# A change to a kernel

A Trainium2 kernel in raw Bass. Each change is traced through the code before it is run; then its result is given, and at the end why.

## The inputs

From the reference program:

~~~python
D_MODEL = 1024
BATCH = 1
SEQ = 2048
DEPTH = 2
N_META = 16
BLOCK = 128
ROPE_THETA = 10000.0
NORM_EPS = 1e-6
NEG_INF = -1e30
A_HEADS = 16
A_KV_HEADS = 2
A_HEAD_DIM = D_MODEL // A_HEADS
A_GROUP = A_HEADS // A_KV_HEADS
A_WINDOW = 128
A_Q_W = A_HEADS * A_HEAD_DIM
A_KV_W = A_KV_HEADS * A_HEAD_DIM
A_QKV = A_Q_W + 2 * A_KV_W
B_HEADS = 16
B_NOPE = 64
B_ROPE = 32
B_V = 64
B_Q_RANK = D_MODEL // 4
B_KV_RANK = D_MODEL // 8
B_IN = B_Q_RANK + B_KV_RANK + B_ROPE
N_GROUPS = 4
EXPERTS_PER_GROUP = 8
N_EXPERTS = N_GROUPS * EXPERTS_PER_GROUP
TOP_K = 2
D_EXPERT = D_MODEL // 4
MOE_BLOCK = 128
N_A_LAYERS = (DEPTH + 1) // 2
N_B_LAYERS = DEPTH // 2
kernel_name = "hybrid_swa_sink_mla_hier_moe_meta"
_drawn_inputs = setup_inputs
def setup_inputs(seed: int = 0) -> dict:
    key = jax.random.key(seed)
    ks = iter(jax.random.split(key, 32))
    f32 = jnp.float32
    def nrm(shape):
        return jax.random.normal(next(ks), shape, f32)
    def dense(shape, fan_in):
        return nrm(shape) * (fan_in ** -0.5)
    def gain(shape):
        return 1.0 + 0.02 * nrm(shape)
    return {
        "x": nrm((BATCH, SEQ, D_MODEL)),
        "meta_tokens": nrm((N_META, D_MODEL)),
        "attn_norm": gain((DEPTH, D_MODEL)),
        "ffn_norm": gain((DEPTH, D_MODEL)),
        "final_norm": gain((D_MODEL,)),
        "a_w_qkv": dense((N_A_LAYERS, D_MODEL, A_QKV), D_MODEL),
        "a_b_qkv": 0.02 * nrm((N_A_LAYERS, A_QKV)),
        "a_sinks": 0.5 * nrm((N_A_LAYERS, A_HEADS)),
        "a_w_o": dense((N_A_LAYERS, A_Q_W, D_MODEL), A_Q_W),
        "a_b_o": 0.02 * nrm((N_A_LAYERS, D_MODEL)),
        "b_w_in": dense((N_B_LAYERS, D_MODEL, B_IN), D_MODEL),
        "b_q_norm": gain((N_B_LAYERS, B_Q_RANK)),
        "b_kv_norm": gain((N_B_LAYERS, B_KV_RANK)),
        "b_w_uq": dense((N_B_LAYERS, B_Q_RANK, B_HEADS * (B_NOPE + B_ROPE)), B_Q_RANK),
        "b_w_ukv": dense((N_B_LAYERS, B_KV_RANK, B_HEADS * (B_NOPE + B_V)), B_KV_RANK),
        "b_w_o": dense((N_B_LAYERS, B_HEADS * B_V, D_MODEL), B_HEADS * B_V),
        "moe_w_group": dense((DEPTH, D_MODEL, N_GROUPS), D_MODEL),
        "moe_b_group": 0.01 * nrm((DEPTH, N_GROUPS)),
        "moe_w_router": dense((DEPTH, D_MODEL, N_EXPERTS), D_MODEL),
        "moe_b_router": 0.01 * nrm((DEPTH, N_EXPERTS)),
        "moe_w_gate": dense((DEPTH, N_EXPERTS, D_MODEL, D_EXPERT), D_MODEL),
        "moe_w_up": dense((DEPTH, N_EXPERTS, D_MODEL, D_EXPERT), D_MODEL),
        "moe_w_down": dense((DEPTH, N_EXPERTS, D_EXPERT, D_MODEL), D_EXPERT),
    }
def setup_inputs(seed=0):
    import zlib
    import numpy as np
    out = dict(_drawn_inputs(seed))
    spreads = {}
    factors = {'final_norm': 2.877,
     'a_sinks': 6.854,
     'b_q_norm': 5.696,
     'b_kv_norm': 6.176,
     'moe_b_group': 3.599}
    for name, (base, spread) in spreads.items():
        noise = np.random.default_rng([zlib.crc32(name.encode()), seed]).standard_normal(out[name].shape)
        drawn = base * np.exp(spread * noise) if base else spread * noise
        out[name] = __import__('jax').numpy.asarray(drawn.astype(out[name].dtype))
    for name, factor in factors.items():
        out[name] = (out[name] * factor).astype(out[name].dtype)
    return out
~~~

## The kernel

This version passes the check below. Parts that the changes do not touch are left out, as marked.

~~~python
import math
from contextlib import ExitStack
import concourse.bass as bass
import numpy as np
from concourse import mybir
F32 = mybir.dt.float32
F32R = mybir.dt.float32r
BF16 = mybir.dt.bfloat16
I32 = mybir.dt.int32
U32 = mybir.dt.uint32
ALU = mybir.AluOpType
ACT = mybir.ActivationFunctionType
AX = mybir.AxisListType
P = 128
D = 1024
DC = D // P
SEQ = 2048
META = 16
NT = 1 + SEQ // P
ROWS = NT * P
EPS = 1e-6
MASKED = -1e30
HEADS, HD = 16, 64
QW, KVW = HEADS * HD, 2 * HD
# ... lines 25 to 30 left out
B_SCALE = QD ** -0.5
KEYS = META + SEQ
GROUPS, PER, EXPERTS = 4, 8, 32
FE = D // 4
FC = FE // P
CAP = 160
OVER = -(-(KEYS - CAP) // P)
# ... lines 38 to 43 stand in the diff
    def back(self, k):
        return At(self.turn, self.c - k, self.unroll)
    @property
    def n(self):
        return self.c if self.turn is None else self.turn * self.unroll + self.c
    def live(self, total=NT):
        return self.turn is not None or 0 <= self.c < total
    def after(self, k):
        return self.turn is not None or self.c >= k
# ... lines 53 to 56 left out
    def uses(self):
        return self.c // 2 if self.turn is None else self.turn * (self.unroll // 2) + self.c // 2
# ... lines 59 to 62 left out
    def uses4(self):
        return self.c // 4 if self.turn is None else self.turn + self.c // 4
    def count(self, per, more):
        return self.n * per + more
def over_steps(eng, first, last, loop_from, loop_to, body, unroll=2):
    for c in range(first, loop_from):
        body(At(None, c))
    if loop_to > loop_from:
        with eng.Fori(0, (loop_to - loop_from) // unroll) as turn:
            for k in range(unroll):
                body(At(turn, loop_from + k, unroll))
# ... lines 74 to 82 left out
    def sb(self, name, shape, dt=F32):
        return self.ctx.enter_context(self.nc.sbuf_tensor(f"{self.tag}_{name}", shape, dt))
    def ps(self, name, shape, dt=F32):
        return self.ctx.enter_context(self.nc.psum_tensor(f"{self.tag}_{name}", shape, dt))
    def sem(self, name):
        self.taken.append(self.nc.alloc_semaphore(f"{self.tag}_{name}"))
        return self.taken[-1]
    def sems(self, name, k):
        return [self.sem(f"{name}{i}") for i in range(k)]
def rows(t, i):
    if i.turn is None:
        return t[i.c * P:(i.c + 1) * P, :]
    return t[0:t.shape[0] // P * P, :].rearrange("(t p) d -> t p d", p=P)[bass.ds(i.n, 1), :, :].rearrange("a p d -> (a p) d")
def tile_at(i):
    return slice(i.c, i.c + 1) if i.turn is None else bass.ds(i.n, 1)
def bcast(vec, n):
    return vec.rearrange("(a n) -> a n", a=1).to_broadcast([P, n])
def attention_a(nc, io, dram):
    with ExitStack() as ctx:
        s = Space(nc, ctx, "aa")
        PAIRS = HEADS // 2
        NP = NT * PAIRS
# ... lines 105 to 127 left out
        v = s.sb("v", [P, NT, KVW])
# ... lines 129 to 149 left out
        consts, early = s.sem("consts"), s.sem("early")
# ... lines 151 to 186 left out
        with nc.Block() as block:
            @block.sync
            def _(sp):
# ... lines 190 to 213 left out
                sp.dma_start(bqkv[:, :], bcast(io["a_b_qkv"][0, :], QKV)).then_inc(consts, 16)
                sp.dma_start(sinks[:, :], bcast(io["a_sinks"][0, :], HEADS)).then_inc(consts, 16)
                sp.dma_start(mask[:, :, :], io["mask_a"].rearrange("(t p) k -> p t k", p=P)).then_inc(consts, 16)
# ... lines 217 to 220 left out
                for k in range(4):
                    for g in range(2):
                        at = META * (2 * k + g)
                        sp.dma_start(vmeta[at:at + META, k, HD * g:HD * g + HD], v[0:META, 0, HD * g:HD * g + HD]).then_inc(vm_ready, 16)
# ... lines 225 to 231 left out
                for b in range(2):
                    sp.wait_ge(o_out[b], 16 * ((NT + 1 - b) // 2))
            @block.gpsimd
            def _(pool):
# ... lines 236 to 240 left out
                pool.wait_ge(consts, 16 * NCONST)
# ... lines 242 to 261 left out
                for n in range(NT):
# ... lines 263 to 270 left out
                    nc.gpsimd.tensor_tensor(qr[:, 0:QW].rearrange("p (h g d) -> p g h d", g=2, d=HD),
                                            qk[:, n % 2, 0:QW].rearrange("p (g h d) -> p g h d", g=2, d=HD),
                                            rot[:, 0:QW].rearrange("p (g h d) -> p g h d", g=2, d=HD), ALU.add).then_inc(roped, 1)
# ... lines 274 to 363 left out
            def _(dve):
                def low(n, b):
                    dve.wait_ge(x_high, 2 * n + 1 + b)
                    nc.vector.tensor_tensor(x_lo[:, 4 * b:4 * b + 4, :].rearrange("p c t -> p (c t)"), PRJ[:, :],
                                            x_hi[:, 4 * b:4 * b + 4, :].rearrange("p c t -> p (c t)").bitcast(F32), ALU.subtract).then_inc(x_split, 1)
                def add(n, g):
# ... lines 370 to 397 left out
                def normalise(H):
# ... lines 399 to 403 left out
                    nc.vector.tensor_tensor(oT[:, n % 2, 512 * b:512 * b + 512], O[:, :], rb[:, H % 2, :], ALU.mult).then_inc(o_ready, 1)
# ... lines 405 to 407 left out
                for c in range(DC):
                    dve.wait_ge(w_high, c + 1)
                    nc.vector.scalar_tensor_tensor(out=w_lo[:, c, :], in0=staged[c % NS], scalar=gcol[:, c:c + 1],
                                                   in1=w_hi[:, c, :].bitcast(F32), op0=ALU.mult, op1=ALU.subtract).then_inc(w_split, 1)
                dve.wait_ge(consts, 16 * NCONST)
# ... lines 413 to 420 left out
                for q in range(NP + 4):
# ... lines 422 to 424 left out
                    if q < NP:
# ... lines 426 to 435 left out
                        if i == 3:
                            dve.drain()
                            nc.vector.tensor_tensor(sarg[:, H % 2, :], psinks[:, 8 * (H % 2):8 * (H % 2) + 8], negmax[:, H % 2, :], ALU.add).then_inc(sink_in, 1)
# ... lines 439 to 574 left out
def project_and_route(nc, io, dram, keep, layer):
    with ExitStack() as ctx:
        s = Space(nc, ctx, f"pr{layer}")
        first = layer == 0
# ... lines 579 to 587 left out
        iota = s.sb("iota", [P, EXPERTS])
# ... lines 589 to 631 left out
        consts = s.sem("consts")
# ... lines 633 to 663 left out
        with nc.Block() as block:
            @block.sync
            def _(sp):
                sp.dma_start(o[:, 0, :], dram["oT"][0:P, :]).then_inc(o_in[0], 16)
                for c in range(DC):
                    if c >= 4:
                        sp.wait_ge(w_split, c - 3)
                    if first:
                        for g in range(2):
                            at = QW // 2 * g + HD * c
                            sp.dma_start(wo[HD * g:HD * g + HD, c % 4, :], io["a_w_o"][0, at:at + HD, :]).then_inc(w_in[c % 4], 16)
                    else:
                        sp.dma_start(wo[:, c % 4, :], io["b_w_o"][0, P * c:P * c + P, :]).then_inc(w_in[c % 4], 16)
                    if c == 3:
                        sp.dma_start(gain[:, :], bcast(io["ffn_norm"][layer, :], D)).then_inc(consts, 16)
                        sp.dma_start(ident[:, :], io["ident"]).then_inc(consts, 16)
                        sp.dma_start(iota[:, :], io["iota"]).then_inc(consts, 16)
                        sp.dma_start(info[:, :, :], io["info"].rearrange("(t p) a -> p t a", p=P)).then_inc(consts, 16)
                        sp.dma_start(base[:, :], io["base"]).then_inc(consts, 16)
                        sp.dma_start(tri[:, :], io["ones_tri"]).then_inc(consts, 16)
                        sp.dma_start(wr[:, :, 0:GROUPS], io["moe_w_group"][layer, :, :].rearrange("(c p) n -> p c n", p=P)).then_inc(consts, 16)
                        sp.dma_start(wr[:, :, GROUPS:NL], io["moe_w_router"][layer, :, :].rearrange("(c p) n -> p c n", p=P)).then_inc(consts, 16)
                sp.wait_ge(zeroed, 1)
                sp.dma_start(dram["slot"].rearrange("(p n) a -> p n a", p=P), free[:, :, :]).then_inc(cleared, 16)
                if first:
                    sp.dma_start(bo[:, :], bcast(io["a_b_o"][0, :], D)).then_inc(consts, 16)
# ... lines 690 to 692 left out
                sp.dma_start(br[:, 0:GROUPS], bcast(io["moe_b_group"][layer, :], GROUPS)).then_inc(keep["bias_in"], 16)
                sp.dma_start(br[:, GROUPS:NL], bcast(io["moe_b_router"][layer, :], EXPERTS)).then_inc(keep["bias_in"], 16)
# ... lines 695 to 719 left out
                for b in range(2):
                    sp.wait_ge(h_out[b], 16 * ((NT + 1 - b) // 2))
                    sp.wait_ge(xn_out[b], 16 * ((NT + 1 - b) // 2))
            @block.gpsimd
            def _(pool):
# ... lines 725 to 732 left out
                pool.wait_ge(consts, 16 * NCONST)
# ... lines 734 to 736 left out
                def bias(i):
                    pool.wait_ge(res_in[i.slot], (i.uses + 1) * 16)
                    nc.gpsimd.tensor_tensor(res[:, i.slot, :], res[:, i.slot, :], bo[:, :], ALU.add).then_inc(biased, 1)
# ... lines 740 to 758 left out
                for b in range(2):
                    pool.wait_ge(scattered[b], 32 * ((NT + 1 - b) // 2))
            @block.scalar
            def _(act):
# ... lines 763 to 771 left out
                for c in range(DC):
                    act.wait_ge(w_in[c % 4], 16 * (2 if first else 1) * (c // 4 + 1))
# ... lines 774 to 797 left out
            def _(dve):
# ... lines 799 to 809 left out
                dve.wait_ge(consts, 16 * NCONST)
                dve.wait_ge(keep["bias_in"], 32 * (layer + 1))
                dve.wait_ge(zeroed, 2)
                def route(j):
# ... lines 814 to 848 left out
                    nc.vector.tensor_tensor(both[:, j.slot, :], hot[:, j.slot, 0, :], hot[:, j.slot, 1, :], ALU.add).then_inc(chosen, 1)
# ... lines 850 to 855 left out
                    nc.vector.tensor_scalar(keep["weights"][:, tile_at(j), :].rearrange("p a k -> p (a k)"), eexp[:, :], esum[:, :], None, ALU.mult)
                    dve.drain().then_inc(weighed, 1)
                def place_tile(j):
# ... lines 859 to 862 left out
                    nc.vector.tensor_tensor(place[:, :], RK[:, 0:EXPERTS], run[:, :], ALU.add)
                    nc.vector.tensor_copy(rowi[:, j.slot, :, :].rearrange("p k a -> p (k a)"), about[:, 3:7])
                    dve.drain()
                    for k in range(2):
                        nc.vector.tensor_tensor_reduce(out=junk[:, :], in0=hot[:, j.slot, k, :], in1=place[:, :], scale=1.0, scalar=0.0,
                                                       op0=ALU.mult, op1=ALU.add, accum_out=dest[:, k:k + 1])
                        dve.drain()
                    nc.vector.tensor_tensor(run[:, :], run[:, :], RK[:, EXPERTS:2 * EXPERTS], ALU.add)
                    nc.vector.tensor_tensor(desti[:, j.slot, :], dest[:, :], about[:, 1:3], ALU.add)
                    dve.drain()
                    dve.drain().then_inc(placed, 1)
                def step(i):
                    j = i.back(1)
                    if j.live():
# ... lines 877 to 879 left out
                        nc.vector.scalar_tensor_tensor(out=xn[:, j.slot, :], in0=h[:, j.slot, :], scalar=rstd[:, j.slot:j.slot + 1],
                                                       in1=gain[:, :], op0=ALU.mult, op1=ALU.mult).then_inc(xn_ready, 1)
# ... lines 882 to 885 left out
                    if i.live():
                        for b in range(2):
                            dve.wait_ge(projected, i.count(2, 1 + b))
                            if b == 0:
                                if first:
# ... lines 891 to 895 left out
                            nc.vector.tensor_tensor(h[:, i.slot, 512 * b:512 * b + 512], PR[:, b, :], res[:, i.slot, 512 * b:512 * b + 512],
                                                    ALU.add).then_inc(h_ready, 1)
                    if i.back(2).live():
                        place_tile(i.back(2))
                over_steps(dve, 0, 2 + NT, 4, NT - 1, step)
                nc.vector.tensor_tensor(cnt[:, 0:EXPERTS], run[:, :], base[:, :], ALU.subtract)
                dve.drain()
                nc.vector.tensor_scalar(junk[:, :], cnt[:, 0:EXPERTS], -float(CAP), 0.0, ALU.add, ALU.max)
                dve.drain()
                nc.vector.reduce_sum(cnt[:, EXPERTS:EXPERTS + 1], junk[:, :], AX.X)
                dve.drain()
                nc.vector.tensor_copy(keep["counts"][:, :], cnt[:, :])
                dve.drain()
            @block.tensor
            def _(pe):
# ... lines 911 to 917 left out
                def products(i, b, c):
                    w = slice(512 * b, 512 * b + 512)
# ... lines 920 to 929 left out
                pe.wait_ge(consts, 16 * NCONST)
# ... lines 931 to 958 left out
                over_steps(pe, 1, 2 + NT, 4, NT - 1, step)
def experts(nc, io, dram, keep, layer):
    with ExitStack() as ctx:
        s = Space(nc, ctx, f"ex{layer}")
        REST = CAP - P
        QN = P // REST
# ... lines 965 to 970 stand in the diff
        wd_hi, wd_lo = s.sb("wd_hi", [P, FC, D], F32R), s.sb("wd_lo", [P, FC, D], F32R)
        slot = s.sb("slot", [P, 4, 2, 2], I32)
        grow = s.sb("grow", [P, 4, 2], I32)
        prow = s.sb("prow", [P, 4, 2], I32)
        x = s.sb("x", [P, 4, D])
        xr = s.sb("xr", [P, 4, QD4])
        xT = s.sb("xT", [P, 2, DC, CAP])
        act_g = s.sb("act_g", [P, 2, FC, CAP])
        h = s.sb("h", [P, 2, FC, CAP])
# ... lines 980 to 986 left out
        consts = s.sem("consts")
# ... lines 988 to 1005 left out
        slots = dram["slot"][0:EXPERTS * STRIDE, :].rearrange("(e r) a -> e r a", r=STRIDE)
        xn_parts = dram["xn"].rearrange("r (j d) -> (r j) d", j=QN)
        y_parts = dram["y"].rearrange("r (j d) -> (r j) d", j=QN)
        def pick(t, e):
            return t[e.c] if e.turn is None else t[bass.ds(e.n, 1)].rearrange("a p n -> (a p) n")
        def pick3(t, e):
            return t[e.c] if e.turn is None else t[bass.ds(e.n, 1)].rearrange("a p c n -> (a p) c n")
        with nc.Block() as block:
            @block.sync
# ... lines 1015 to 1020 stand in the diff
                    sp.dma_start(slot[:, e.slot4, 0, :], pick(slots[:, 0:P, :], e)).then_inc(slot_in[e.slot4], 16)
                    for j in range(QN):
                        sp.dma_start(slot[REST * j:REST * j + REST, e.slot4, 1, :], pick(slots[:, P:CAP, :], e)).then_inc(slot_in[e.slot4], 16)
                def step(e):
                    if e.c == 0:
                        slots_of(e)
# ... lines 1027 to 1029 left out
                    if e.live(EXPERTS):
                        if e.after(4):
                            sp.wait_ge(gated, e.back(4).count(1, 1))
                        sp.dma_start(wg[:, e.slot4, :, :],
                                     pick3(io["moe_w_gate"][layer].rearrange("e (c p) f -> e p c f", p=P), e)).then_inc(gu_in[e.slot4], 16)
                        sp.dma_start(wu[:, e.slot4, :, :],
                                     pick3(io["moe_w_up"][layer].rearrange("e (c p) f -> e p c f", p=P), e)).then_inc(gu_in[e.slot4], 16)
                    f = e.back(1)
                    if f.live(EXPERTS):
                        if f.after(4):
                            sp.wait_ge(downed, f.back(4).count(3, 3))
                        sp.dma_start(wd[:, f.slot4, :, :],
                                     pick3(io["moe_w_down"][layer].rearrange("e (c p) f -> e p c f", p=P), f)).then_inc(d_in[f.slot4], 16)
                over_steps(sp, 0, 1 + EXPERTS, 6, EXPERTS - 2, step, unroll=4)
            @block.gpsimd
            def _(pool):
                def gather(e):
# ... lines 1047 to 1050 left out
                    pool.indirect_dma_start(x[:, e.slot4, :], None, dram["xn"],
                                            bass.IndirectOffsetOnAxis(ap=grow[:, e.slot4, 0:1], axis=0)).then_inc(x_in[e.slot4], 16)
                    pool.indirect_dma_start(xr[:, e.slot4, :], None, xn_parts,
                                            bass.IndirectOffsetOnAxis(ap=grow[:, e.slot4, 1:2], axis=0)).then_inc(x_in[e.slot4], 16)
                def step(e):
# ... lines 1056 to 1061 left out
                    if f.live(EXPERTS):
# ... lines 1063 to 1066 left out
                        pool.indirect_dma_start(dram["y"], bass.IndirectOffsetOnAxis(ap=prow[:, f.slot4, 0:1], axis=0),
                                                y[:, f.slot, :], None, bounds_check=2 * ROWS - 1, oob_is_err=False).then_inc(y_out[f.slot], 16)
                        pool.indirect_dma_start(y_parts, bass.IndirectOffsetOnAxis(ap=prow[:, f.slot4, 1:2], axis=0),
# ... lines 1070 to 1074 left out
            def _(act):
                def step(e):
                    if e.live(EXPERTS):
# ... lines 1078 to 1080 left out
                        nc.scalar.copy(xT[:, e.slot, :, P:CAP].rearrange("p (j k) t -> p k j t", k=DC // QN),
# ... lines 1082 to 1088 left out
                    if f.live(EXPERTS):
# ... lines 1090 to 1092 left out
                        nc.scalar.activation(act_g[:, f.slot, :, :].rearrange("p c t -> p (c t)"), G[:, f.slot, 0:FC * CAP], ACT.Silu).then_inc(silued, 1)
                    if g.live(EXPERTS):
                        if g.after(2):
                            act.wait_ge(y_out[g.slot], g.uses * 32)
                        act.wait_ge(downed, g.count(3, 1))
                        nc.scalar.copy(y[:, g.slot, 0:512], Y[:, g.c % 2, :]).then_inc(y_act, 1)
                        act.wait_ge(downed, g.count(3, 3))
                        nc.scalar.copy(yr[:, g.slot, :], Y[:, g.c % 2, 0:QD4]).then_inc(y_act, 1)
                over_steps(act, 0, 2 + EXPERTS, 4, EXPERTS, step, unroll=4)
            @block.vector
# ... lines 1103 to 1109 stand in the diff
                        dve.wait_ge(x_in[e.slot4], e.uses4 * 32)
                    nc.vector.tensor_scalar(grow[:, e.slot4, 1:2], slot[:, e.slot4, 1, 0:1], float(QN), quarter[:, :], ALU.mult, ALU.add)
                    nc.vector.tensor_copy(grow[:, e.slot4, 0:1], slot[:, e.slot4, 0, 0:1])
                    dve.drain().then_inc(sources, 1)
                def find_places(e):
                    if e.after(4):
                        dve.wait_ge(y_out[e.slot], (e.uses - 1) * 32)
# ... lines 1117 to 1123 stand in the diff
                        find_places(e)
                    if e.back(-2).live(EXPERTS):
                        find_sources(e.back(-2))
                    if e.live(EXPERTS):
                        dve.wait_ge(flipped, e.count(3, 2))
                        nc.vector.tensor_copy(xT[:, e.slot, 4:8, 0:P], T[:, (1 + e.c) % 2, :].rearrange("p (c t) -> p c t", t=P)).then_inc(x_dve, 1)
                    f, g = e.back(1), e.back(2)
# ... lines 1131 to 1136 left out
                    if f.live(EXPERTS):
# ... lines 1138 to 1140 left out
                        nc.vector.tensor_tensor(h[:, f.slot, :, :].rearrange("p c t -> p (c t)"), act_g[:, f.slot, :, :].rearrange("p c t -> p (c t)"),
                                                U[:, f.slot, 0:FC * CAP], ALU.mult)
# ... lines 1143 to 1145 left out
                        low_part(h_lo[:, f.slot, :, :], h[:, f.slot, :, 0:P], h_hi[:, f.slot, :, :]).then_inc(h_ready, 1)
                    if g.live(EXPERTS):
                        if g.after(2):
                            dve.wait_ge(y_out[g.slot], g.uses * 32)
                        dve.wait_ge(downed, g.count(3, 2))
                        nc.vector.tensor_copy(y[:, g.slot, 512:D], Y[:, (1 + g.c) % 2, :]).then_inc(y_dve, 1)
# ... lines 1152 to 1158 stand in the diff
                        for b in range(2):
                            if b == 0 and e.after(1):
                                pe.wait_ge(x_dve, e.count(1, 0))
                            if b == 1 and e.after(1):
                                pe.wait_ge(x_act, e.count(2, 0))
                            for c in range(4 * b, 4 * b + 4):
                                last = nc.tensor.transpose(T[:, (b + e.c) % 2, P * (c % 4):P * (c % 4) + P], x[:, e.slot4, P * c:P * c + P], ident[:, :])
# ... lines 1166 to 1171 left out
                    if f.live(EXPERTS):
# ... lines 1173 to 1177 left out
                        for w, out in ((wg, G), (wu, U)):
                            for k in range(FC):
                                for c in range(DC):
                                    last = nc.tensor.matmul(out[:, f.slot, CAP * k:CAP * k + CAP], w[:, f.slot4, c, P * k:P * k + P], xT[:, f.slot, c, :],
# ... lines 1182 to 1184 left out
                    if g.live(EXPERTS):
                        pe.wait_ge(d_split, g.count(1, 1))
                        pe.wait_ge(h_ready, g.count(1, 1))
                        for b in range(2):
                            if g.after(1):
                                pe.wait_ge(y_act if b else y_dve, g.count(2 if b else 1, 0))
                            for k in range(FC):
                                hi, lo = h_hi[:, g.slot, k, :], h_lo[:, g.slot, k, :]
                                w = slice(512 * b, 512 * b + 512)
# ... lines 1194 to 1199 left out
                        for k in range(FC):
                            for j in range(QN):
                                last = nc.tensor.matmul(Y[REST * j:REST * j + REST, g.c % 2, 0:QD4], h[:, g.slot, k, P:CAP],
# ... lines 1203 to 1205 left out
def combine_and_project_b(nc, io, dram, keep):
    with ExitStack() as ctx:
# ... lines 1208 to 1269 left out
        with nc.Block() as block:
# ... lines 1271 to 1417 left out
            def _(dve):
                dve.wait_ge(gain_in, 16)
                def normalise(i):
# ... lines 1421 to 1423 left out
                        w = keep["weights"][:, :, k][:, tile_at(i)]
# ... lines 1425 to 1432 left out
                    nc.vector.scalar_tensor_tensor(out=xn[:, :], in0=h[:, i.slot, :], scalar=rstd[:, i.slot:i.slot + 1],
                                                   in1=gain[:, :], op0=ALU.mult, op1=ALU.mult).then_inc(xn_ready, 1)
# ... lines 1435 to 1478 left out
            def _(pe):
                pe.wait_ge(ident_in, 16)
                def step(i):
# ... lines 1482 to 1490 left out
                    if j.live():
# ... lines 1492 to 1494 left out
                        for b in range(2):
                            if j.after(2):
                                pe.wait_ge(qT_dve if b else qT_act, j.back(2).count(2, 1))
                            for cc in range(4):
                                at = P * (4 * b + cc)
# ... lines 1500 to 1544 left out
def attention_b(nc, io, dram):
# ... lines 1546 to 1548 left out
    RING = 4
# ... lines 1550 to 1573 left out
    for U in range(-1, NU):
        while taken < len(scans) and taken < (12 if U < 0 else min(2 * U + 44, 4 * U + 18)):
# ... lines 1576 to 1578 left out
            if taken == len(scans) or scans[taken][:2] != scan[:2]:
                p, g = scan[:2]
                at = work[U] if U < 0 else work[U + 1]
# ... lines 1582 to 1589 left out
    index = {job: j for j, (U, job) in enumerate(jobs)}
# ... lines 1591 to 1597 left out
    with ExitStack() as ctx:
# ... lines 1599 to 1618 left out
        consts = s.sem("consts")
# ... lines 1620 to 1638 left out
        def width(U):
# ... lines 1640 to 1653 left out
        with nc.Block() as block:
            @block.sync
            def _(sp):
                def load(p):
# ... lines 1658 to 1665 left out
                    if p >= 2:
                        sp.wait_ge(summed, pv_counts[PU * (p - 1) - 1])
                        sp.wait_ge(filled, index["early", p - 2, NG] + 1)
# ... lines 1669 to 1672 left out
                sp.dma_start(ident[:, :], io["ident"]).then_inc(consts, 16)
                sp.dma_start(identb[:, :], io["identb"]).then_inc(consts, 16)
                sp.dma_start(mask[:, :], io["mask_b"]).then_inc(consts, 16)
                sp.dma_start(maskT[:, :], io["mask_bT"]).then_inc(consts, 16)
# ... lines 1677 to 1693 left out
            def _(pool):
# ... lines 1695 to 1701 left out
                def lower(p, i):
                    hi, lo = split_piece(p, i)
                    pool.wait_ge(high, 16 * p + i + 1)
                    nc.gpsimd.tensor_tensor(lo, lo.bitcast(F32), hi.bitcast(F32), ALU.subtract).then_inc(low, 1)
                    pool.drain()
                def add(U):
# ... lines 1708 to 1711 left out
                    if U == opens[p, g]:
                        if NG * p + g >= 2:
                            before = (p, g - 2) if g >= 2 else (p - 1, g + 2)
                            pool.wait_ge(filled, index[("divide", *before)] + 1)
                        nc.gpsimd.tensor_copy(to, pT[0:r, U % RING, :, 0:n]).then_inc(added_pool, 1)
                    else:
                        nc.gpsimd.tensor_tensor(to, to, pT[0:r, U % RING, :, 0:n], ALU.add).then_inc(added_pool, 1)
                    pool.drain()
                    if U == closes[p, g]:
                        if g > 0:
                            pool.wait_ge(added_dve, dve_adds[U])
                            nc.gpsimd.tensor_tensor(acc[:, G, :, :], acc[:, G, :, :], acc2[:, G, :, :], ALU.add).then_inc(merged, 1)
# ... lines 1724 to 1737 left out
            def _(act):
# ... lines 1739 to 1744 left out
                for U in range(NU):
# ... lines 1746 to 1748 left out
                    if U >= RING:
                        V = U - RING
                        if units[V][1] == NG:
                            act.wait_ge(filled, index["early", units[V][0], NG] + 1)
# ... lines 1753 to 1763 left out
            def _(dve):
                dve.wait_ge(cleared, 1)
                def scan(j, p, g, h, t, c):
                    n = chunks_of(t)[c][1]
                    dve.wait_ge(filled, j + 1)
                    nc.vector.reduce_max(mx[:, h, t, c:c + 1], W[:, j % 2, 0:n], AX.X).then_inc(emptied, 1)
# ... lines 1770 to 1787 left out
                def divide(j, p, g):
# ... lines 1789 to 1795 left out
                    nc.vector.tensor_tensor(o[:, g % 2, :], O[:, g % 2, :], den[:, :], ALU.mult).then_inc(o_ready, 1)
                def early(j, p):
# ... lines 1798 to 1802 left out
                    nc.vector.tensor_tensor(o0[:, :], W[:, j % 2, 0:P], den[:, 0:P], ALU.mult).then_inc(o0_ready, 1)
                    dve.drain().then_inc(emptied, 1)
                def add(U):
# ... lines 1806 to 1813 left out
                    else:
                        dve.drain()
                        nc.vector.tensor_tensor(to, to, pT[:, U % RING, :, 0:n], ALU.add).then_inc(added_dve, 1)
                for U in range(-1, NU + 8):
                    for job in work[U]:
                        kind, *at = job
                        if kind == "scan":
                            scan(index[job], *at)
                        if kind == "reduce":
                            reduce(*at)
                        if kind == "shift":
                            shift(index[job], *at)
                        if kind == "divide":
                            divide(index[job], *at)
                        if kind == "early":
                            early(index[job], at[0])
                    if 1 <= U <= NU and on_dve(U - 1):
                        add(U - 1)
            @block.tensor
            def _(pe):
                pe.wait_ge(consts, 16 * 4)
                pe.wait_ge(cleared, 1)
                def score(U):
                    p, g, b = units[U]
                    n, at = width(U), P * first_tile(U)
                    kb = slice(META + P * (b - 1), META + P * b) if b else slice(0, P)
# ... lines 1840 to 1845 left out
                    for h in range(2):
                        to, qs = S[:, U % 2, h, 0:n], slice(at, at + n)
# ... lines 1848 to 1867 left out
                def shift(j, p, g, h):
                    pe.wait_ge(m_ready, NG * p + g % NG + 1)
                    room(j)
                    for k in range(2 if g == NG else 4):
                        one = m[:, k, 0:1] if g == NG else m[:, h, 4 * g + 1 + k:4 * g + 2 + k]
                        last = nc.tensor.transpose(W[:, j % 2, P * k:P * k + P], one.to_broadcast([P, P]), ident[:, :])
# ... lines 1874 to 1881 left out
                def early(j, p):
# ... lines 1883 to 1886 left out
                    for h in range(2):
                        weights = pT[0:META, U % RING, h, 0:P]
                        nc.tensor.matmul(W[HD * h:HD * h + HD, j % 2, 0:P], v[0:META, p % 2, h, 0, :], weights, start=True, stop=True)
                        last = nc.tensor.matmul(W[HD * h:HD * h + HD, j % 2, P:2 * P], ones[0:META, :], weights, start=True, stop=True)
                    last.then_inc(filled, 1)
                def attend(U):
                    p, g, b = units[U]
                    n, r, G = width(U), depth(U), NG * p + g
# ... lines 1895 to 1903 left out
                for U in range(-1, NU + 8):
                    if 0 <= U < NU:
                        score(U)
                    for job in work[U]:
                        kind, *at = job
                        if kind == "scan":
                            scan(index[job], *at)
                        if kind == "shift":
                            shift(index[job], *at)
                        if kind == "divide":
                            divide(index[job], *at)
                        if kind == "early":
                            early(index[job], at[0])
# ... lines 1917 to 1932 stand in the diff
        ident = s.sb("ident", [P, P])
        wg = s.sb("wg", [P, DC, FE])
        wu = s.sb("wu", [P, DC, FE])
        wd = s.sb("wd", [P, FC, D])
        slot = s.sb("slot", [P, 2], I32)
        x = s.sb("x", [P, D])
# ... lines 1939 to 1949 left out
        def of_expert(t):
            return t[bass.ds(e, 1)].rearrange("a p n -> (a p) n")
        with nc.Block() as block:
            @block.sync
            def _(sp):
                sp.dma_start(slot[:, :], dram["slot"][bass.ds(start, P), :]).then_inc(slot_in, 16)
                sp.dma_start(ident[:, :], io["ident"]).then_inc(ident_in, 16)
                for w, name in ((wg, "moe_w_gate"), (wu, "moe_w_up")):
                    sp.dma_start(w[:, :, :].rearrange("p c f -> p (c f)"),
                                 of_expert(io[name][layer].rearrange("e (p c) f -> e p (c f)", c=DC))).then_inc(gu_in, 16)
                sp.dma_start(wd[:, :, :].rearrange("p c f -> p (c f)"),
                             of_expert(io["moe_w_down"][layer].rearrange("e (p c) f -> e p (c f)", c=FC))).then_inc(d_in, 16)
            @block.gpsimd
            def _(pool):
                pool.wait_ge(slot_in, 16)
                pool.indirect_dma_start(x[:, :], None, dram["xn"], bass.IndirectOffsetOnAxis(ap=slot[:, 0:1], axis=0)).then_inc(x_in, 16)
                pool.wait_ge(y_ready, 2)
                pool.indirect_dma_start(dram["y"], bass.IndirectOffsetOnAxis(ap=slot[:, 1:2], axis=0), y[:, :], None,
# ... lines 1968 to 1979 left out
            def _(dve):
                dve.wait_ge(silued, 1)
                nc.vector.tensor_tensor(hT[:, :, :].rearrange("p c t -> p (c t)"), act_g[:, :, :].rearrange("p c t -> p (c t)"),
                                        U[:, 0:FC * P], ALU.mult).then_inc(h_ready, 1)
# ... lines 1984 to 2008 left out
def finish(nc, io, dram, keep, out):
    with ExitStack() as ctx:
# ... lines 2011 to 2019 left out
        consts = s.sem("consts")
# ... lines 2021 to 2028 left out
        NB = NT - 1
        with nc.Block() as block:
            @block.sync
            def _(sp):
                sp.dma_start(gain[:, :], bcast(io["final_norm"], D)).then_inc(consts, 16)
# ... lines 2034 to 2039 left out
                def step(i):
                    if i.turn is None and i.c == 0:
# ... lines 2042 to 2053 left out
            def _(pool):
                nc.gpsimd.memset(half[:, :], -0.5)
                pool.drain()
                def step(i):
                    pool.wait_ge(squared, i.count(1, 1))
                    pool.sem_inc(held, 1)
                    nc.gpsimd.tensor_scalar(rstd[:, i.slot:i.slot + 1], ssq[:, i.slot:i.slot + 1], 1.0 / D, EPS, ALU.mult, ALU.add)
# ... lines 2061 to 2071 left out
            def _(dve):
                dve.wait_ge(consts, 16)
                def step(i):
                    if i.live(NB):
                        dve.wait_ge(h_in[i.slot4], (i.uses4 + 1) * 16)
                        dve.wait_ge(y_in[i.slot4], (i.uses4 + 1) * 16)
                        for k in range(2):
                            w = keep["weights"][:, :, k]
                            w = w[:, i.c + 1:i.c + 2] if i.turn is None else w[:, bass.ds(i.n + 1, 1)]
                            nc.vector.scalar_tensor_tensor(out=h[:, i.slot4, :], in0=y[:, i.slot4, k, :], scalar=w, in1=h[:, i.slot4, :],
                                                           op0=ALU.mult, op1=ALU.add)
# ... lines 2083 to 2086 left out
                    if j.live(NB):
# ... lines 2088 to 2090 left out
                        nc.vector.scalar_tensor_tensor(out=xn[:, j.slot, :], in0=h[:, j.slot4, :], scalar=rstd[:, j.slot:j.slot + 1],
                                                       in1=gain[:, :], op0=ALU.mult, op1=ALU.mult).then_inc(xn_ready, 1)
                over_steps(dve, 0, 1 + NB, 4, NB, step, unroll=4)
def program(nc, io, out):
    dram = {}
    def scratch(name, shape, dt=F32):
        dram[name] = nc.dram_tensor(f"scratch_{name}", shape, dt, kind="Internal").ap()
    scratch("oT", (ROWS, D))
    scratch("h", (ROWS, D))
    scratch("xn", (ROWS + P, D))
    scratch("slot", (SLOTS, 2), I32)
    scratch("y", (2 * ROWS, D))
    scratch("qT", (HEADS, QD, ROWS))
    scratch("kT", (HEADS, HD, KEYS))
    scratch("kpeT", (ROPE, KEYS))
# ... lines 2106 to 2112 stand in the diff
        experts_beyond(nc, io, dram, keep, 0)
        combine_and_project_b(nc, io, dram, keep)
        attention_b(nc, io, dram)
        project_and_route(nc, io, dram, keep, 1)
        experts(nc, io, dram, keep, 1)
        experts_beyond(nc, io, dram, keep, 1)
        finish(nc, io, dram, keep, out.rearrange("o t d -> (o t) d"))
# ... lines 2120 to 2122 left out
def shape_constants():
    pos = np.zeros((NT, P), np.float32)
    pos[0, :META] = np.arange(META)
    pos[1:] = META + np.arange(SEQ).reshape(NT - 1, P)
# ... lines 2127 to 2140 left out
    info[:, 1] = np.where(pad, EXPERTS * STRIDE + np.arange(ROWS) % P, 0)
    info[:, 2] = np.where(pad, EXPERTS * STRIDE + P + np.arange(ROWS) % P, 0)
    info[:, 3] = info[:, 5] = np.arange(ROWS)
    info[:, 4], info[:, 6] = 2 * np.arange(ROWS), 2 * np.arange(ROWS) + 1
    return {
# ... lines 2146 to 2153 left out
        "quarter": (np.arange(P, dtype=np.float32) // (CAP - P)).astype(np.float32).reshape(P, 1),
        "iota": np.tile(np.arange(EXPERTS, dtype=np.float32), (P, 1)),
        "base": np.tile(np.arange(EXPERTS, dtype=np.float32) * STRIDE, (P, 1)),
# ... lines 2157 to 2167 left out
    io = {k[3:]: nc.dram_tensor(k, a.shape, mybir.dt.from_np(a.dtype), kind="ExternalInput").ap() for k, a in arrays.items()}
# ... lines 2169 to 2172 left out
~~~

## The check

Each version is built for the chip and then run in the instruction-level simulator with its race detector on. The run must end, and the outputs must be finite and agree with the reference within bounds. A version can fail by a data race, a semaphore race, a deadlock, NaN or inf, wrong values, a read of memory that it has not written, or a refusal by the build. The simulator fills memory that was never written with NaN and refuses most reads of bytes that still belong to an earlier tile. The race detector takes semaphore waits and drains, with what follows from them, as order. Queue order serves between TensorE's matmuls and transposes, except in the row-tile case below; on another engine it does not order a compute instruction's write after an earlier compute instruction's read, whatever the distance. It also counts as data races, when nothing orders them, two engines on one PSUM bank and 32-partition quadrant, reads included; two matmuls from different row tiles of one tiling mode into one bank and quadrant; and two Pool instructions in which different Q7 cores both read or both write the same 16 partitions, the cores being counted from each operand's start partition. A wait on an engine's compute instruction covers its earlier compute instructions. Most reads of SBUF or PSUM bytes last written under another tensor's name are refused, padding included.

## Change 1, to the kernel above

~~~diff
--- before.py
+++ after.py
@@ -38,6 +38,8 @@
 STRIDE = CAP + OVER * P
 SLOTS = EXPERTS * STRIDE + 2 * P
 TC = [(0, P), (P, CAP - P)]
+BEYOND = 2 * KEYS // P
+assert CAP > P and BEYOND == EXPERTS
 class At:
     def __init__(self, turn, c, unroll=2):
         self.turn, self.c, self.unroll = turn, c, unroll
@@ -965,6 +967,14 @@
         QD4 = D // QN
         ident = s.sb("ident", [P, P])
         quarter = s.sb("quarter", [P, 1])
+        index = s.sb("index", [1, EXPERTS])
+        limit = s.sb("limit", [1, OVER])
+        grid = s.sb("grid", [1, EXPERTS, EXPERTS])
+        blocks = s.sb("blocks", [1, EXPERTS])
+        upto = s.sb("upto", [1, EXPERTS])
+        whose = s.sb("whose", [1, BEYOND])
+        ahead = s.sb("ahead", [1, BEYOND])
+        first = s.sb("first", [1, BEYOND])
         wg = s.sb("wg", [P, 4, DC, FE])
         wu = s.sb("wu", [P, 4, DC, FE])
         wd = s.sb("wd", [P, 4, FC, D])
@@ -1015,6 +1025,7 @@
             def _(sp):
                 sp.dma_start(ident[:, :], io["ident"]).then_inc(consts, 16)
                 sp.dma_start(quarter[:, :], io["quarter"]).then_inc(consts, 16)
+                sp.dma_start(index[:, :], io["iota"][0:1, :]).then_inc(consts, 16)
                 def slots_of(e):
                     if e.after(4):
                         sp.wait_ge(listed, e.back(4).count(1, 1))
@@ -1103,7 +1114,7 @@
             def _(dve):
                 def low_part(low, whole, high):
                     return nc.vector.tensor_tensor(low, whole, high.bitcast(F32), ALU.subtract)
-                dve.wait_ge(consts, 32)
+                dve.wait_ge(consts, 48)
                 def find_sources(e):
                     dve.wait_ge(slot_in[e.slot4], (e.uses4 + 1) * 16 * (1 + QN))
                     if e.after(4):
@@ -1117,7 +1128,44 @@
                     nc.vector.tensor_scalar(prow[:, e.slot4, 1:2], slot[:, e.slot4, 1, 1:2], float(QN), quarter[:, :], ALU.mult, ALU.add)
                     nc.vector.tensor_copy(prow[:, e.slot4, 0:1], slot[:, e.slot4, 0, 1:2])
                     dve.drain().then_inc(listed, 1)
+                def along(t, of, width):
+                    return t.unsqueeze(2).to_broadcast([1, of, width])
+                def across(t, of, width):
+                    return t.unsqueeze(1).to_broadcast([1, of, width])
+                def list_beyond():
+                    nc.vector.tensor_scalar(limit[:, :], index[:, 0:OVER], float(P), float(CAP), ALU.mult, ALU.add)
+                    dve.drain()
+                    nc.vector.tensor_tensor(grid[:, :, 0:OVER], along(keep["counts"][0:1, 0:EXPERTS], EXPERTS, OVER),
+                                            across(limit[:, :], EXPERTS, OVER), ALU.is_gt)
+                    dve.drain()
+                    nc.vector.reduce_sum(blocks[:, :], grid[:, :, 0:OVER], AX.X)
+                    dve.drain()
+                    nc.vector.tensor_tensor(grid[:, :, :], along(index[:, :], EXPERTS, EXPERTS), across(index[:, :], EXPERTS, EXPERTS), ALU.is_ge)
+                    dve.drain()
+                    nc.vector.tensor_tensor(grid[:, :, :], grid[:, :, :], across(blocks[:, :], EXPERTS, EXPERTS), ALU.mult)
+                    dve.drain()
+                    nc.vector.reduce_sum(upto[:, :], grid[:, :, :], AX.X)
+                    dve.drain()
+                    nc.vector.tensor_copy(keep["extra"][0:1, 0:1], upto[:, EXPERTS - 1:EXPERTS])
+                    nc.vector.tensor_tensor(grid[:, :, :], along(index[:, :], BEYOND, EXPERTS), across(upto[:, :], BEYOND, EXPERTS), ALU.is_ge)
+                    dve.drain()
+                    nc.vector.reduce_sum(whose[:, :], grid[:, :, :], AX.X)
+                    dve.drain()
+                    nc.vector.tensor_tensor(grid[:, :, :], grid[:, :, :], across(blocks[:, :], BEYOND, EXPERTS), ALU.mult)
+                    dve.drain()
+                    nc.vector.reduce_sum(ahead[:, :], grid[:, :, :], AX.X)
+                    nc.vector.tensor_scalar(whose[:, :], whose[:, :], float(EXPERTS - 1), None, ALU.min)
+                    dve.drain()
+                    nc.vector.tensor_tensor(ahead[:, :], index[:, 0:BEYOND], ahead[:, :], ALU.subtract)
+                    nc.vector.tensor_copy(keep["extra"][0:1, 1:1 + BEYOND], whose[:, :])
+                    nc.vector.tensor_scalar(first[:, :], whose[:, :], float(STRIDE), float(CAP), ALU.mult, ALU.add)
+                    dve.drain()
+                    nc.vector.scalar_tensor_tensor(out=keep["extra"][0:1, 1 + BEYOND:1 + 2 * BEYOND], in0=ahead[:, :], scalar=float(P), in1=first[:, :],
+                                                   op0=ALU.mult, op1=ALU.add)
+                    dve.drain()
                 def step(e):
+                    if e.c == 3 and e.turn is None:
+                        list_beyond()
                     if e.c == 0 and e.turn is None:
                         find_sources(e)
                         find_sources(e.back(-1))
@@ -1152,7 +1200,7 @@
                 over_steps(dve, 0, 2 + EXPERTS, 4, EXPERTS - 4, step, unroll=4)
             @block.tensor
             def _(pe):
-                pe.wait_ge(consts, 32)
+                pe.wait_ge(consts, 48)
                 def step(e):
                     if e.live(EXPERTS):
                         pe.wait_ge(x_in[e.slot4], (e.uses4 + 1) * 32)
@@ -1917,16 +1965,16 @@
                     if 0 <= U - 2 < NU and units[U - 2][1] < NG:
                         attend(U - 2)
 def experts_beyond(nc, io, dram, keep, layer):
-    counts = keep["counts"]
-    def count(at):
-        return nc.values_load(counts[0:1, at], min_val=0, max_val=2 * KEYS)
-    with nc.If(count(slice(EXPERTS, EXPERTS + 1)) > 0):
-        with nc.Fori(0, EXPERTS) as e:
-            n = count(bass.ds(e, 1))
-            with nc.If(n > CAP):
-                with nc.Fori(0, OVER) as b:
-                    with nc.If(n > b * P + CAP):
-                        expert_block(nc, io, dram, layer, e, e * STRIDE + b * P + CAP)
+    extra = keep["extra"]
+    def entry(at, most):
+        return nc.values_load(extra[0:1, at], min_val=0, max_val=most)
+    n = entry(slice(0, 1), BEYOND)
+    with nc.If(n > 0):
+        with nc.Fori(0, BEYOND) as i:
+            with nc.If(n > i):
+                e = entry(bass.ds(i + 1, 1), EXPERTS - 1)
+                start = entry(bass.ds(i + (1 + BEYOND), 1), EXPERTS * STRIDE)
+                expert_block(nc, io, dram, layer, e, start)
 def expert_block(nc, io, dram, layer, e, start):
     with ExitStack() as ctx:
         s = Space(nc, ctx, f"eb{layer}")
@@ -2106,7 +2154,8 @@
     scratch("v", (HEADS, P, NT, HD))
     with ExitStack() as ctx:
         s = Space(nc, ctx, "keep")
-        keep = {"weights": s.sb("weights", [P, NT, 2]), "counts": s.sb("counts", [P, EXPERTS + 1], I32), "bias_in": s.sem("bias_in")}
+        keep = {"weights": s.sb("weights", [P, NT, 2]), "counts": s.sb("counts", [P, EXPERTS + 1]),
+                "extra": s.sb("extra", [P, 1 + 2 * BEYOND], I32), "bias_in": s.sem("bias_in")}
         attention_a(nc, io, dram)
         project_and_route(nc, io, dram, keep, 0)
         experts(nc, io, dram, keep, 0)
~~~

### Trace

1. The hunks in order.
   - `BEYOND = 2 * KEYS // P` is added with an assert.
   - `experts` gains eight one-partition SBUF tensors: `index`, `limit`, `grid`, `blocks`, `upto`, `whose`, `ahead`, `first`.
   - SP gets a third DMA on `consts`, and the DVE and PE waits go from 32 to 48.
   - DVE gains `list_beyond`, called at `e.c == 3 and e.turn is None`. It reads `keep["counts"]` and writes `keep["extra"]`.
   - `experts_beyond` becomes one loop over a list in place of two nested loops.
   - `keep["counts"]` turns from I32 to F32, and `keep["extra"]`, [P, 65] I32, is new.

2. Constants. KEYS = 16 + 2048 = 2064, so 2 * KEYS // 128 = 4128 // 128 = 32 = EXPERTS, and CAP = 160 > 128. The assert holds. OVER = ceil(1904 / 128) = 15, and STRIDE = 160 + 15 * 128 = 2080. Can the list overflow 32 entries? An expert with n > 160 rows takes ceil((n - 160) / 128) blocks, at most (n - 33) / 128. The sum stays below 4128 / 128 = 32.25, so at most 32 entries, and the list holds them all.

3. `consts`. SP issues `ident`, `quarter` and `index`, each +16, for a total of 48. The DMA notes say only the full count means all data has landed. DVE waits 48 before `index` or `quarter` is read, and PE waits 48 before `ident`. All three increments are issued before `step`, and SP waits for nothing ahead of them, so no cycle arises. An old wait of 32 on another engine would be ambiguous now, but the printed users of `ident` and `quarter` are PE and DVE only. The Pool and Activation openings are partly left out.

4. When does the list run? `over_steps(dve, 0, 34, 4, 28, step, unroll=4)` gives c = 0, 1, 2, 3 with turn None, then loop bodies with c = 4..7 and a turn (six turns), then c = 28..33. `e.c == 3` holds exactly once, outside the loop. The call contains no wait and no semaphore increment, so it only delays DVE. Counts such as `listed`, `sources` and `x_dve` keep their values.

5. Who writes `counts` before it is read? In `project_and_route`, `nc.vector.tensor_copy(keep["counts"][:, :], cnt[:, :])` writes all 33 columns under that name and is followed by `dve.drain()`. The copy is now fp32 to fp32. The counts are small integers: `run` minus `base` stays below 66,561, exact in fp32. Is an integer reader of `counts` left anywhere? The only printed one was the removed `count` helper. The new reader is a DVE `is_gt` in fp32, so the dtype change agrees with its use.

6. DVE hazards, line by line.
   - `limit` is written, then drain. The first `grid[:, :, 0:OVER]` write reads `limit` and `counts`, then drain.
   - `blocks` reads that same slice, then drain. The full `grid` write comes after that drain, so the write after read is ordered.
   - The product in place follows a drain. `upto` reads it, then drain.
   - The copy into `extra[0:1, 0:1]` and the next `grid` write both read `upto`. They write different tensors, and the previous reader of `grid` is before the drain.
   - `whose` reads `grid`, drain, product in place, drain.
   - `reduce_sum(ahead)` and `tensor_scalar(whose, whose, min)` touch different outputs. The `whose` input was drained long before.
   - After a drain, `ahead = index - ahead` (in place), the copy of `whose` into columns 1..32, and `first` are mutually disjoint apart from shared reads of `whose`.
   - Drain, then the last instruction reads `ahead` and `first` and writes columns 33..64. A drain ends it.

   Could the in-place forms break? Each element is read at the address it is written to, with no shifted overlap. Every dependent pair has a drain between it, which the race detector counts as order.

7. Operands. `along(counts[0:1, 0:32], 32, 15)` is [1,32,1] widened to [1,32,15]. `across(limit)` is [1,1,15] widened to [1,32,15], matching `grid[:, :, 0:15]`. The square forms are all [1,32,32], since BEYOND = EXPERTS. Reductions over `AX.X` give [1,32] in fp32, so no low-precision sum arises. All tensors are in SBUF and every operand starts at partition 0, so the Vector page's two-quadrant hang cannot apply. Zero-step reads are sources only. `unsqueeze` is not used in the printed old code; nothing printed contradicts it, and a small doubt stays.

8. Values by hand. Take expert 2 with 300 rows, expert 5 with 170, the others below 161. Limits are 160, 288, 416, ...: blocks[2] = 2, blocks[5] = 1. `index[a] >= index[b]` times blocks[b] gives an inclusive prefix: upto = 0,0,2,2,2,3,3,... and extra[0] = 3.
   - i = 0: upto <= 0 for experts 0 and 1, whose = 2, ahead = 0, start = 2 * 2080 + 160.
   - i = 1: whose = 2, ahead = 0, start = 4160 + 160 + 128.
   - i = 2: upto <= 2 for experts 0..4, whose = 5, ahead = 2, start = 5 * 2080 + 160.
   - i = 31: every upto is <= 31, so the count is 32, clipped to 31. The start entry is meaningless, but `nc.If(n > i)` skips it.

   These are the same (e, b) pairs as the old nested loops. Exactly 160 rows gives 160 > 160, false, as the old `n > CAP` did. All numbers stay below 2^24 and are whole, so the conversion to I32 is exact.

9. `experts_beyond`. n is at most 32 = its `max_val`. `bass.ds(i + 1, 1)` spans columns 1..32, and `bass.ds(i + 33, 1)` spans 33..64 of 65, in bounds. e is at most 31. A declared start of 66,560 plus 128 is 66,688, against SLOTS = 66,560 + 256 = 66,816, so the DRAM slice fits even at the declared limit. Loaded starts are at most 31 * 2080 + 160 + 14 * 128 = 66,432. The loads read partition 0 only, and all 65 columns there are written; partitions 1..127 of `extra` are never read.

10. Is the write of `extra` ordered with the loads of all engines? DVE drains at c = 3, then runs thirty more steps before the `Block` of `experts` ends. The loads come after that block. The old code relied on a block end for `counts` in the same manner, but one block earlier. Here `list_beyond` has its own final drain, so no write is in flight at the join. Layer 1 rewrites `extra` only after layer 0's loop and several more blocks.

11. Space. `grid` is 32 * 32 * 4 = 4096 bytes, and the others bring the growth to about 5 KiB per partition. The printed large tensors (three weight buffers of 32 KiB, `x` 16 KiB, `wd_hi` and `wd_lo` 16 KiB, `xT` 10 KiB, and smaller ones) come to roughly 150 KiB. The 208 KiB figure is distant, though a few allocations are left out. No PSUM is added. `expert_block` itself is unchanged, and each pass through it still ends its own block before the next.

12. Weighing. No fault was found: the sequence is drained throughout, the list reproduces the old jobs, and the indices stay in range. The riskiest new access is the load of `extra` by every engine right after `experts`. It is closed by the last `dve.drain()` in `list_beyond` together with the block end. Remaining doubt lies in the unprinted `consts` waits and in how the builder takes the broadcast views and register values. The forecast is that the version passes.

Verdict before the run: it passes the check (chance of passing: 86 in 100).

### Result

The version passed the check. It also gave the right result on a Trainium2 chip.

## Why change 1 passed

A near version failed with a data race:

~~~text
RaceCondition: Single-core race (core 0)
WRITE(ex0_grid) without proper synchronization with prior op READ(ex0_grid) which is DVE instruction #1550, but this WRITE is only synchronized with DVE instructions through #1549.
Prior Instruction I-10120 : DVE TensorReduce out=[dt.float32@ex0_blocks_set:[[32, 1], [1, 32]]] in=[dt.float32@ex0_grid_set:[[1024, 1], [32, 32], [1, 15]]] op=AluOpType.add axis=AxisListType.X 
Current Instruction I-10121 : DVE TensorTensor out=[dt.float32@ex0_grid_set:[[1024, 1], [1, 1024]]] in=[dt.float32@ex0_index_set:[[32, 1], [1, 32], [0, 32]], dt.float32@ex0_index_set:[[32, 1], [0, 32], [1, 32]]] op=AluOpType.is_ge 
~~~

From that version to this one:

~~~diff
--- before.py
+++ after.py
@@ -975,4 +975,5 @@
         whose = s.sb("whose", [1, BEYOND])
         ahead = s.sb("ahead", [1, BEYOND])
+        first = s.sb("first", [1, BEYOND])
         wg = s.sb("wg", [P, 4, DC, FE])
         wu = s.sb("wu", [P, 4, DC, FE])
@@ -1139,4 +1140,5 @@
                     dve.drain()
                     nc.vector.reduce_sum(blocks[:, :], grid[:, :, 0:OVER], AX.X)
+                    dve.drain()
                     nc.vector.tensor_tensor(grid[:, :, :], along(index[:, :], EXPERTS, EXPERTS), across(index[:, :], EXPERTS, EXPERTS), ALU.is_ge)
                     dve.drain()
@@ -1149,4 +1151,5 @@
                     dve.drain()
                     nc.vector.reduce_sum(whose[:, :], grid[:, :, :], AX.X)
+                    dve.drain()
                     nc.vector.tensor_tensor(grid[:, :, :], grid[:, :, :], across(blocks[:, :], BEYOND, EXPERTS), ALU.mult)
                     dve.drain()
@@ -1156,7 +1159,7 @@
                     nc.vector.tensor_tensor(ahead[:, :], index[:, 0:BEYOND], ahead[:, :], ALU.subtract)
                     nc.vector.tensor_copy(keep["extra"][0:1, 1:1 + BEYOND], whose[:, :])
-                    nc.vector.tensor_scalar(whose[:, :], whose[:, :], float(STRIDE), float(CAP), ALU.mult, ALU.add)
-                    dve.drain()
-                    nc.vector.scalar_tensor_tensor(out=keep["extra"][0:1, 1 + BEYOND:1 + 2 * BEYOND], in0=ahead[:, :], scalar=float(P), in1=whose[:, :],
+                    nc.vector.tensor_scalar(first[:, :], whose[:, :], float(STRIDE), float(CAP), ALU.mult, ALU.add)
+                    dve.drain()
+                    nc.vector.scalar_tensor_tensor(out=keep["extra"][0:1, 1 + BEYOND:1 + 2 * BEYOND], in0=ahead[:, :], scalar=float(P), in1=first[:, :],
                                                    op0=ALU.mult, op1=ALU.add)
                     dve.drain()
~~~

The version could most easily have broken where one `grid` buffer is reused. `reduce_sum(blocks[:, :], grid[:, :, 0:OVER], AX.X)` reads it, and the next instruction rewrites all of it. The added `dve.drain()` between them keeps the order.

The near version lacks that drain. Its message names the pair: the WRITE by I-10121, the `is_ge` TensorTensor, after the READ by I-10120, the TensorReduce over 32 by 15 elements of `ex0_grid`. The write was synchronized only through #1549, while the reader was #1550.

Two more places of the same kind are likely races there, though the run stopped at the first. One is `reduce_sum(whose...)` followed by the in-place product. The other is the `tensor_copy` of `whose` into `extra` followed by a rewrite of `whose`. The passing version has a drain at the first and the separate tensor `first` at the second.

The deciding rule is the check's: on an engine other than TensorE, queue order does not order a compute instruction's write after an earlier compute instruction's read. The Vector engine page measures read-after-write without a semaphore as stale, but gives no such measurement for a write after a read. The near version on the chip is not run.

The trace in hindsight. Step 6 decided it: it walks the reused `grid`, finds the drain before each rewrite, and sees that `whose`, `first` and `extra` share only reads in the last group. Step 2's 32 entries, step 8's starts and step 9's maximum of 66,432 recount correctly. The pass settles the doubts in step 7 about `unsqueeze` and the broadcast views, and in step 3 about the unprinted `consts` waits, for this check. Step 11's total rested partly on left-out allocations; the build accepted it. Step 10's block-end ordering rested on unprinted builder behaviour, and the run agrees with it.

To carry over. When a new Vector engine sequence reuses a scratch tensor, look for a drain or wait between each read and the next write of the same bytes, as well as between each write and its reader; a separate output tensor also removes the hazard.
